# A change to a kernel

A Trainium2 kernel in Tile. Each change is traced through the code before it is run; then its result is given, and at the end why.

## The inputs

From the reference program:

~~~python
D_MODEL = 1024
BATCH = 1
SEQ = 1024
DEPTH = 1
GRID_W = 64
HEAD_DIM = 64
N_HEADS_DIL = 8
N_HEADS_NA = 8
WIDTH_DIL = N_HEADS_DIL * HEAD_DIM
WIDTH_NA = N_HEADS_NA * HEAD_DIM
DIL_PATTERNS = ((128, 1), (512, 4), (2048, 16))
QUERY_BLOCK = 64
NA_ROWS_MAX = 8
NA_COLS = 16
T5_BUCKETS = 32
T5_MAX_DISTANCE = 1024
D_FF = 2816
CONV_WIDTH = 3
RMS_EPS = 1e-6
IN_SPLITS = (WIDTH_DIL, WIDTH_DIL, WIDTH_DIL, WIDTH_NA, WIDTH_NA, WIDTH_NA, D_MODEL, D_MODEL)
IN_COLS = sum(IN_SPLITS)
kernel_name = "hybrid_dilated_neighbourhood_gated_encoder"
_drawn_inputs = setup_inputs
def setup_inputs(seed: int = 0) -> dict:
    key = jax.random.key(seed)
    ks = jax.random.split(key, 20)
    f32 = jnp.float32
    nrm = lambda k, shape, s: (jax.random.normal(k, shape, f32) * s)
    return {
        "x": nrm(ks[0], (BATCH, SEQ, D_MODEL), 1.0),
        "c": nrm(ks[1], (BATCH, D_MODEL), 1.0),
        "w_ada": nrm(ks[2], (DEPTH, D_MODEL, 6 * D_MODEL), D_MODEL ** -0.5),
        "b_ada": nrm(ks[3], (DEPTH, 6 * D_MODEL), 0.02),
        "g_mix": 1.0 + nrm(ks[4], (DEPTH, D_MODEL), 0.02),
        "w_in": nrm(ks[5], (DEPTH, D_MODEL, IN_COLS), D_MODEL ** -0.5),
        "rel_bias": nrm(ks[6], (T5_BUCKETS, N_HEADS_DIL), 0.5),
        "na_rpb": nrm(ks[7], (DEPTH, N_HEADS_NA, 2 * NA_ROWS_MAX - 1, 2 * NA_COLS - 1), 0.5),
        "w_branch_dil": nrm(ks[8], (DEPTH, WIDTH_DIL, D_MODEL), WIDTH_DIL ** -0.5),
        "w_branch_na": nrm(ks[9], (DEPTH, WIDTH_NA, D_MODEL), WIDTH_NA ** -0.5),
        "w_out": nrm(ks[10], (DEPTH, D_MODEL, D_MODEL), D_MODEL ** -0.5),
        "g_ffn": 1.0 + nrm(ks[11], (DEPTH, D_MODEL), 0.02),
        "w_up": nrm(ks[12], (DEPTH, D_MODEL, 2 * D_FF), D_MODEL ** -0.5),
        "conv_w": nrm(ks[13], (DEPTH, CONV_WIDTH, 2 * D_FF), CONV_WIDTH ** -0.5),
        "conv_b": nrm(ks[14], (DEPTH, 2 * D_FF), 0.01),
        "w_down": nrm(ks[15], (DEPTH, D_FF, D_MODEL), D_FF ** -0.5),
        "g_final": 1.0 + nrm(ks[16], (D_MODEL,), 0.02),
    }
def setup_inputs(seed=0):
    import zlib
    import numpy as np
    out = dict(_drawn_inputs(seed))
    spreads = {}
    factors = {'g_mix': 8.0, 'g_ffn': 4.053, 'conv_b': 21.502, 'g_final': 8.289}
    for name, (base, spread) in spreads.items():
        noise = np.random.default_rng([zlib.crc32(name.encode()), seed]).standard_normal(out[name].shape)
        drawn = base * np.exp(spread * noise) if base else spread * noise
        out[name] = __import__('jax').numpy.asarray(drawn.astype(out[name].dtype))
    for name, factor in factors.items():
        out[name] = (out[name] * factor).astype(out[name].dtype)
    return out
~~~

## The kernel

This version passes the check below. Parts that the changes do not touch are left out, as marked.

~~~python
import contextlib
import math
import itertools
import numpy as np
import concourse.bass as bass
from concourse import mybir
FT = mybir.dt.float32
FR = mybir.dt.float32r
AF = mybir.ActivationFunctionType
OP = mybir.AluOpType
PSUM = bass.MemoryType.PSUM
DRAM = bass.MemoryType.DRAM
S = 1024
D = 1024
KT = 8
FF = 22
# ... lines 17 to 19 left out
G = 3
NA_T0 = (0, 2, 6, 10)
NA_NC = (6, 8, 8, 6)
def hybrid_encoder(tc, xT, c, w_ada, small, w_in, w_v, p1_bias, p23_bias, na_bias, ln2_mult, ident, w_br, w_out,
                   w_up, w_down, out):
    nc = tc.nc
    act, dve, pool, pe, sp = nc.scalar, nc.vector, nc.gpsimd, nc.tensor, nc.sync
    const = tc.alloc_tile_pool(name="const", bufs=1)
    wpool = tc.alloc_tile_pool(name="w", bufs=2)
    dram = tc.alloc_tile_pool(name="scr", bufs=1, space=DRAM)
# ... lines 30 to 43 left out
    def split(raw, hi, lo, lo_eng):
        act.activation(hi, raw, AF.Copy)
        lo_eng.tensor_tensor(lo, raw, f(hi), OP.subtract)
    def w_load(src):
        raw = wpool.tile([128, KT, 128], FT, name="wraw")
        sp.dma_start(raw, src)
        return raw
    def w_split(raw, lo_eng):
        hi = wpool.tile([128, KT, 128], FR, name="whi")
        lo = wpool.tile([128, KT, 128], FR, name="wlo")
# ... lines 54 to 71 left out
    def rstd_of(pcol, n):
        r = wpool.tile([128, 64], FT, name="rs", bufs=2)
        dve.tensor_scalar(r[:, :n], pcol[:, :n], 1.0 / D, EPS, OP.mult, OP.add)
# ... lines 75 to 82 left out
    def h_tile(dtype=FR):
        return hpool.tile([128, 512], dtype, name="h", bufs=32)
    xpool = tc.alloc_tile_pool(name="xs", bufs=4, side="right", reuse_waits="tile")
    def x_tile():
        return xpool.tile([128, S], FT, name="x")
    va_s = dram.tile([S, 512], FT, name="vas")
    va_b = dram.tile([9, 128, 512], FT, name="vab")
    vb_c = dram.tile([S, 512], FT, name="vbc")
    va_f = va_b.rearrange("j p n -> (j p) n")
    vb_s = [va_s[0:384], va_s[384:896], va_f[0:512], va_f[512:896]]
    g_scr = dram.tile([16, 128, S], FT, name="gs")
    o_scr = [dram.tile([4, 128, S], FT, name=n) for n in ("oa", "ob")]
# ... lines 95 to 97 left out
    def t16(tag, dtype=FR):
# ... lines 99 to 110 left out
    def ada_rows(rows, n=KT):
        acc, out = (t[:, :rows[0].shape[1]] for t in (bank(6), small_tile()))
        last = min(n, KT - 1)
        for t in range(last + 1):
            dst = out if t == last else acc
            col = ones if t == n else cs[:, t:t + 1]
            if t == 0:
                dve.tensor_scalar(dst, rows[t], col, None, OP.mult)
            else:
                dve.scalar_tensor_tensor(dst, rows[t], col, acc, OP.mult, OP.add)
            yield out
    def ada_scaled(rows, n=0):
        for t in range(n, KT):
            act.activation(rows[t], rows[t], AF.Copy, scale=cs[:, t:t + 1])
# ... lines 125 to 153 left out
    def x_load(hf):
        x = []
        for kp in range(4):
            t = x_tile() if hf == 0 else wpool.tile([128, S], FT, name=("whi", "wlo")[kp % 2])
# ... lines 158 to 160 left out
    def normed(x, k, pb):
        dve.tensor_tensor(x[k], x[k], pb, OP.mult)
    def modulated(x, hf, k):
# ... lines 164 to 166 left out
        act.activation(hi, t, AF.Copy)
        return lambda: dve.tensor_tensor(lo, t, f(hi), OP.subtract)
# ... lines 169 to 171 left out
    def piece_bias(ks, pa):
# ... lines 173 to 176 left out
        dve.scalar_tensor_tensor(am1[:, ks], cc[0][:, 1], 1.0, g_mix[:, ks], OP.add, OP.mult)
    def raw_tile(br):
        return early.tile([128, 2, 512], FT, name="vraw", bufs=2) if br else \
            wpool.tile([128, 2, 512], FT, name="wraw")
# ... lines 181 to 187 left out
    def v_products(br, hf, k, banks, ts=range(4)):
# ... lines 189 to 195 left out
    def v_out(br, hf, banks):
        for t in list(banks)[::2]:
            vs = raw_tile(br)
            for i in range(2):
                act.activation(vs[:, i], banks[t + i], AF.Copy)
# ... lines 201 to 209 left out
    dve.tensor_tensor(cs, cs, sig, OP.mult)
    with tc.manual_schedule(engines={e.engine for e in (sp, act, dve, pool, pe)}):
        x = [x_load(0)]
        halves0 = ada_halves()
        pieces = [((0,), next(halves0))]
        sp.dma_start(sm, small)
        rows, raws = {}, [[v_load(br, 0) for br in range(2)]]
        pieces.append(((1,), next(halves0)))
        next(halves0, None)
        for j in range(1, 4):
            pieces.append(((2 * j, 2 * j + 1), ada_load(j, ("t0", "t1")[j % 2])))
            raws.append([v_load(br, j) for br in range(2)])
        x.append(x_load(1))
# ... lines 223 to 230 left out
        for k in range(KT):
# ... lines 232 to 235 left out
            else:
                accs.append(sq)
# ... lines 238 to 242 left out
        for _ in range(3):
            next(summed)
        through(ada_scaled(pieces[0][1], 6))
        r = wpool.tile([128, 64], FT, name="rs", bufs=2)
        dve.tensor_scalar(r[:, :4], pcol[:, :4], 1.0 / D, EPS, OP.mult, OP.add)
        act.activation(r[:, :4], r[:, :4], AF.Sqrt)
        next(summed)
# ... lines 250 to 260 left out
        act.activation(pbs, pb, AF.Copy)
# ... lines 262 to 269 left out
        for p, (ks, _) in enumerate(pieces):
# ... lines 271 to 275 left out
            for k in ks:
                low = modulated(x[0], 0, k)
                for _ in range(2):
                    next(summed)
# ... lines 280 to 314 left out
        scaled, summed = ada_scaled(rows[5]), ada_rows(rows[6])
        lows, qk_raw, ended = [], [], {}
        def second(k):
            if k < KT:
                normed(x[1], k, pb)
            if k > 1:
                lows.pop(0)()
                ended[6] = next(summed)
            if 0 < k <= KT:
                lows.append(modulated(x[1], 1, k - 1))
                ended[5] = next(scaled)
# ... lines 326 to 336 left out
        for k in range(KT):
            if k == 1:
                v_out(*old.pop())
# ... lines 340 to 367 left out
    dve.scalar_tensor_tensor(am2, ada[:, 32:40], 1.0, g_ffn, OP.add, OP.mult)
# ... lines 369 to 374 left out
    def qk_tiles(br, pr, ws=None):
        qt, kt = ((0, 4), (12, 16))[br]
        qs = [qkpool.tile([128, S], FR, name="qs") for _ in range(2)]
        ks = [qkpool.tile([128, S], FR, name="ks") for _ in range(2)]
        kl = [qkpool.tile([128, S], FR, name="kl") for _ in range(2)]
        qb = []
        def q_half(hf, w, p=None):
# ... lines 382 to 388 left out
            for i in range(2):
# ... lines 390 to 394 left out
                act.activation(d[a], pp[a], AF.Copy)
                dve.tensor_tensor(d[b], pp[a], f(d[a]), OP.subtract)
# ... lines 397 to 404 left out
        def q_blocks():
            for i in range(2):
                q = qkpool.tile([128, S], FR, name="qb", bufs=2)
                for r in range(4):
                    pool.tensor_scalar(q.rearrange("p (b r j) -> p r b j", b=8, r=4)[:, r],
                                       f(qs[i][:, 256 * r:256 * r + 256]).rearrange("p (b j) -> p b j", b=8), 1.0, None,
                                       OP.mult)
                qb.append(q)
        def k_half(hf, w, p=None):
# ... lines 414 to 417 left out
            for i in range(2):
# ... lines 419 to 424 left out
                act.activation(kh[a], pp[a], AF.Copy, scale=0.125)
                dve.scalar_tensor_tensor(ll[a], pp[a], 0.125, f(kh[a]), OP.mult, OP.subtract)
# ... lines 427 to 459 left out
    def v_tile(load, head, parts):
        vv = sm_pool.tile([128, 16, 128], FR, name="vv")
        lo = vv[:, :, 64:128]
        load(head, f(lo))
        for m, cs_ in parts:
            act.activation(vv[:m, cs_, 0:64], f(lo[:m, cs_]), AF.Copy)
            pool.tensor_tensor(lo[:m, cs_], f(lo[:m, cs_]), f(vv[:m, cs_, 0:64]), OP.subtract)
# ... lines 467 to 486 left out
    def finish_o(po, dst):
        act.activation(dst, po[64:128], AF.Copy)
# ... lines 489 to 495 left out
    def attend_dil(pr, qk, work):
        qs, ks, kl, qb = qk
        u = [work.tile([128, S], FT, name=n) for n in ("u1", "u23")]
        st = sm_pool.tile([128, 2, 4, 8], FT, name="st")
        for i in range(2):
            head = 2 * pr + i
            a = slice(64 * i, 64 * i + 64)
            bt, vv = early_inputs.pop(0) if early_inputs else dil_inputs(head)
# ... lines 504 to 510 left out
            def split_t(pt):
                th, tl = work.tile([128, 512], FR, name="th", bufs=3), work.tile([128, 512], FR, name="tl", bufs=3)
                act.activation(th, pt, AF.Copy)
                dve.tensor_tensor(tl, pt, f(th), OP.subtract)
                return th, tl
            for r in range(4):
                s = ps_l.tile([128, 512], FT, name="S")
# ... lines 518 to 543 left out
            for n, bs in enumerate(((0, 7), (1, 2), (3, 4), (5, 6))):
                s = ps_l.tile([128, 512], FT, name="S")
# ... lines 546 to 587 left out
        xs = work.tile([128, 2, 2, 8], FT, name="xs")
# ... lines 589 to 591 left out
        fa = work.tile([128, 2, 2, 8], FT, name="fa")
        fb = work.tile([128, 2, 2, 8], FT, name="fb")
        fl = work.tile([128, 2, 8], FT, name="fl")
        dve.tensor_tensor(fl, st[:, :, 0], xs[:, :, 0], OP.min)
        dve.tensor_tensor(fa[:, 0], fl, st[:, :, 0], OP.subtract)
        dve.tensor_tensor(fa[:, 1], fl, xs[:, :, 0], OP.subtract)
        act.activation(fa, fa, AF.Exp)
        dve.tensor_tensor(fb[:, 0], fa[:, 0], st[:, :, 1], OP.mult)
        dve.tensor_tensor(fb[:, 1], fa[:, 1], xs[:, :, 1], OP.mult)
        dve.tensor_tensor(fl, fb[:, 0], fb[:, 1], OP.add)
        dve.reciprocal(fl, fl)
        for g in range(2):
            dve.tensor_tensor(fa[:, g], fa[:, g], fl, OP.mult)
        fx = work.tile([128, 2, 8], FT, name="fx")
# ... lines 606 to 608 left out
        for g, fac in ((0, fa[:, 0]), (1, fx)):
            for z in range(2):
                fw = sm_pool.tile([128, 4, 2, 64], FT, name="P", bufs=5)
                act.activation(fw, fac[:, :, 4 * z:4 * z + 4].rearrange("p i b -> p b i")
                               .rearrange("p b (i o) -> p b i o", o=1).to_broadcast([128, 4, 2, 64]), AF.Copy)
# ... lines 614 to 617 left out
                dve.tensor_tensor(dst, dst, pt, OP.mult)
# ... lines 619 to 623 left out
    def attend_na(pr, qk, work):
        qs, ks, kl, qb = qk
        oT = work.tile([128, S], FT, name="u1")
        for i in range(2):
# ... lines 628 to 630 left out
            st = work.tile([128, 2, 8], FT, name="stb")
# ... lines 632 to 634 left out
            for cb in range(4):
# ... lines 636 to 640 left out
                for R in range(2):
                    s = ps_l.tile([128, 512], FT, name="S")
# ... lines 643 to 654 left out
                for R in range(2):
                    pp = P[:, R, :kn]
                    (pool, dve)[R].tensor_scalar(pp, pp, st[:, 1, 2 * cb + R:2 * cb + R + 1], None, OP.mult)
                pn[cb] = P
            for pair in ((0, 3), (1, 2)):
# ... lines 660 to 662 left out
                spots.append([(pair[0], 2, 0), (pair[0], 2, 1), (pair[1], 2, 0), (pair[1], 2, 1)])
                for sp4 in spots:
# ... lines 665 to 667 left out
                    th = work.tile([128, 512], FR, name="th", bufs=3)
                    tl = work.tile([128, 512], FR, name="tl", bufs=3)
                    act.activation(th[:m], pt[:m], AF.Copy)
                    dve.tensor_tensor(tl[:m], pt[:m], f(th[:m]), OP.subtract)
                    t3.append((th, tl))
# ... lines 673 to 681 left out
                for y, cb in enumerate(pair):
                    dst = oT[a].rearrange("p (r w t) -> p w r t", r=4, w=16)[:, :, :, 4 * cb:4 * cb + 4]
                    pv = po[:, 256 * y:256 * y + 256].rearrange("p (w r t) -> p w r t", w=16, r=4)
                    act.activation(dst, pv[64:128], AF.Copy)
                    dve.tensor_tensor(dst, pv[0:64], dst, OP.add)
        sp.dma_start(o_scr[1][pr], oT)
    def gate_tile(t):
        w = weights(w_in[24 + t], pool)
        for hf, cols in enumerate(halves):
# ... lines 691 to 693 left out
            act.activation(g, p, AF.Copy)
            sp.dma_start(g_scr[t][:, cols], g)
    gspool = tc.alloc_tile_pool(name="gs", bufs=2, side="right", reuse_waits="tile")
    with tc.tile_pool(name="at", bufs=2, reuse_waits="tile") as work:
        counts = (2, 2, 2, 2, 1, 1, 0, 6)
        for n in range(8):
            (attend_dil, attend_na)[n // 4](n % 4, qk, work)
# ... lines 701 to 717 left out
    mxpool = tc.alloc_tile_pool(name="mx", bufs=1, side="right", reuse_waits="tile")
    def half_tile(dtype=FT):
        return mxpool.tile([128, 512], dtype, name="x2", bufs=16)
    def load_x(src, hf, m):
        x = half_tile()
        sp.dma_start(x, src[m][:, halves[hf]])
        return x
    x2 = [[], []]
    mpool = tc.alloc_tile_pool(name="mg", bufs=1, side="right", reuse_waits="tile")
    ms = [mpool.tile([128, KT, S], FR, name=n) for n in ("mhi", "mlo")]
    def o_operands(br, tp):
        o = [tp.tile([128, 4, S], FR, name=f"o{br}{n}") for n in ("hi", "lo")]
        for hf in range(2):
# ... lines 731 to 738 left out
    with tc.tile_pool(name="gate", bufs=1, reuse_waits="tile") as work:
        sp_order.enter_context(tc.manual_schedule(engines={sp.engine}))
        w_raw = {m: w_load(w_br[m]) for m in range(2)}
        w_next = w_split(w_raw.pop(0), pool)
        o.append(o_operands(1, work))
        for m in range(KT):
            w = w_next
            w_raw[m + 2] = w_load(w_br[m + 2] if m + 2 < KT else w_out[m + 2 - KT])
            w_next = w_split(w_raw.pop(m + 1), pool)
            for hf in range(2):
                sg = []
                for br in range(2):
                    g = work.tile([128, 512], FT, name="g", bufs=8)
# ... lines 752 to 755 left out
                    dve.tensor_tensor(g, p, g, OP.mult)
                    sg.append(g)
                dve.tensor_tensor(sg[0], sg[0], sg[1], OP.add)
                split(sg[0], ms[0][:, m, halves[hf]], ms[1][:, m, halves[hf]], dve)
                x2[hf].append(half_tile())
                sp.dma_start(x2[hf][-1], xT[hf, m // 2][:, m % 2])
        sp_order.close()
    out_raw = [w_raw.pop(KT + 1)]
    opool.release()
    def operand(t, hi, lo, lo_eng):
        act.activation(hi, t, AF.Copy)
        lo_eng.tensor_tensor(lo, t, f(hi), OP.subtract)
# ... lines 768 to 773 left out
    def w_pair(n):
        return (wpool.tile([128, KT, 128], FR, name=t).rearrange("p (a b) m -> p a b m", a=2)[:, :, :n]
                for t in ("whi", "wlo"))
    def a_operands(raw, n, work, st, last=False, ws=None):
        a11, a12, a21, a22 = raw[0][:, 0], raw[0][:, 1], raw[1][:, 0], raw[1][:, 1]
        ws = big([128, 2, n, 128]) if ws is None else ws
        S2, S1 = ws[:, 0], ws[:, 1]
        pool.tensor_tensor(S1, a21, a22, OP.add)
        pool.tensor_tensor(S2, S1, a11, OP.subtract)
        pool.tensor_tensor(a21, a11, a21, OP.subtract)
        pair(st, raw[0], ("11", "12"), *w_pair(n))
        yield
        hi, lo = (work(t).tile([128, 2, n, 128], FR, name=t, bufs=3) for t in ("wsh", "wsl"))
        pair(st, ws, ("S2", "S1"), hi, lo)
        dve.tensor_tensor(a12, a12, S2, OP.subtract)
        yield
        hi, lo = (work(t).tile([128, 2, n, 128], FR, name=t, bufs=3) for t in ("wsh", "wsl"))
        pair(st, raw[1], ("S3", "22"), hi, lo)
        yield
        s4 = work("wsl").tile([128, 2, n, 128], FR, name="wsl", bufs=3) if last else big([128, 2, n, 128], FR)
        pair(st, raw[0][:, 1:2], ("S4",), s4[:, 0:1], s4[:, 1:2])
        yield
    class FirstParts:
# ... lines 797 to 799 left out
        def sums(self):
            self.ws = big([128, 2, 4, 128])
            pool.tensor_tensor(self.ws[:, 1], self.a21, self.a22, OP.add)
            pool.tensor_tensor(self.ws[:, 0], self.ws[:, 1], self.a11, OP.subtract)
        def third(self):
            pool.tensor_tensor(self.a21, self.a11, self.a21, OP.subtract)
        def fourth(self):
            pool.tensor_tensor(self.a12, self.a12, self.ws[:, 0], OP.subtract)
        def split11(self, eng):
            pair(self.st, self.raw[0], ("11", "12"), *w_pair(4), eng)
        def split_s(self, work):
            pair(self.st, self.ws, ("S2", "S1"), *(work.tile([128, 2, 4, 128], FR, name=t, bufs=3)
                                                   for t in ("wsh", "wsl")))
        def split_s3(self, rooms):
            pair(self.st, self.raw[1], ("S3", "22"), *rooms)
        def split_s4(self):
            s4 = big([128, 2, 4, 128], FR)
            pair(self.st, self.raw[0][:, 1:2], ("S4",), s4[:, 0:1], s4[:, 1:2])
    def products(st, n, moving, done, seq=range(7), spot=None, orders={}):
# ... lines 819 to 822 left out
        def tmp(x_):
            c[x_] = wide()
            return c[x_]
        for j in seq:
# ... lines 827 to 837 left out
            if j == 0:
                act.activation(tmp("t"), psum, AF.Copy)
# ... lines 840 to 856 left out
    def reserve(tile_pool, tags):
        for name, size, bufs in tags:
            tile_pool.tile([128, size // 4], FT, name=name, bufs=bufs)
    keep = tc.alloc_tile_pool(name="keep", bufs=1, reuse_waits="tile")
    reserve(keep, (("wc", 2048, 5), ("big", 4096, 9)))
    def wide(dtype=FT):
        return keep.tile([128, 512], dtype, name="wc", bufs=5)
    def big(shape, dtype=FT):
        return keep.tile(shape, dtype, name="big", bufs=9)
# ... lines 866 to 868 left out
    def moved(n, k, src, then=None):
        if n in dops:
            hi, lo = (t[:, k] for t in dops[n])
        else:
            hi, lo = (work1[n].tile([128, 512], FR, name=n + e, bufs=G) for e in "hl")
        copy = ps.tile([128, 512], FT, name="stage", tag=next(stages))
        act.activation(copy, src, AF.Copy)
        act.activation(hi, src, AF.Copy)
        dve.tensor_tensor(lo, copy, f(hi), OP.subtract)
# ... lines 878 to 880 left out
    def a_load(i):
        ra = big([128, S])
        sp.dma_start(ra, a_scr[i])
        return ra
    def b_operands(g0, mov):
# ... lines 886 to 888 left out
        t1 = [wide() for _ in range(G)]
        for k in range(G):
            b11, t2, b21, b22 = b[k]
            pool.tensor_tensor(t1[k], t2, b11, OP.subtract)
            pool.tensor_tensor(t2, b22, t1[k], OP.subtract)
        yield
        for n, src in (("B11", 0), ("T2", 1), ("T1", None), ("T3", 0), ("B21", 2), ("B22", 3), ("T4", 2)):
# ... lines 896 to 898 left out
            for k in range(G):
                b11, t2, b21, b22 = b[k]
                def then(copy):
                    if n == "T2":
                        dve.tensor_tensor(b11, copy, b11, OP.subtract)
                    if n == "B21":
                        dve.tensor_tensor(b21, copy, t2, OP.subtract)
                mov[n].append(moved(n, k, t1[k] if n == "T1" else b[k][src], then))
            yield
    def early_operand(k):
        lo = f(dops["B11"][1][:, k])
        sp.dma_start(lo, a_scr[k][:, :512])
        movs[0].setdefault("B11", []).append(moved("B11", k, lo))
# ... lines 912 to 920 left out
            yield
    def acc(m, hf, src):
        xx = x3[m, hf]
        dve.scalar_tensor_tensor(xx, src, ada[:, 40 + m:41 + m], xx, OP.mult, OP.add)
    jobs = [(g0, q) for g0 in range(0, 9, G) for q in range(4)]
    def down_load(g0, q):
        raw = []
        for i in range(2):
            r = wpool.tile([128, KT, 128], FT, name="wraw").rearrange("p (a b) m -> p a b m", a=2)[:, :, :G]
            sp.dma_start(r, w_down[q + 4 * i].rearrange("p (a b) m -> p a b m", a=2)[:, :, g0:g0 + G])
            raw.append(r)
        return raw
    oppools = [tc.alloc_tile_pool(name=n, bufs=1, reuse_waits="tile") for n in ("B11", "B21")]
    ops = {n: [p.tile([128, 4, 512], FR, name=n + e) for e in ("hi", "lo")] for n, p in zip(("B11", "B21"), oppools)}
    x_scr = dram.tile([KT, 128, S], FT, name="xs")
    a_scr = dram.tile([FF, 128, S], FT, name="as")
    shift2 = ada[:, 24:32]
    dshift = am1[:, :4]
    dve.tensor_tensor(dshift, shift2[:, 4:], shift2[:, :4], OP.subtract)
    def shifted(src, b, hi, lo):
        act.activation(hi, src, AF.Identity, bias=b)
        dve.scalar_tensor_tensor(lo, src, b, f(hi), OP.add, OP.subtract)
    def out_tile(hf, m, sqa, scaled):
        cols = halves[hf]
        w = out_w.pop()
        if hf + m < KT:
            out_w.append(w_split(out_raw.pop() if out_raw else w_load(w_out[(m + 1) % KT]), pool))
        p = ps.tile([128, 512], FT, name="pj", bufs=6)
        product(p, w, lambda k: [t[:, k, cols] for t in ms])
        xx = x2[hf][m]
        dve.scalar_tensor_tensor(xx, p, ada[:, 16 + m:17 + m], xx, OP.mult, OP.add)
        sp.dma_start(x_scr[m][:, cols], xx)
        sq = sqa if m == 0 else wide()
        if m == KT - 1 and hf == 0:
            dve.tensor_tensor(sq, xx, xx, OP.mult)
        else:
            act.activation(sq, xx, AF.Square)
        act.activation(scaled, xx, AF.Copy, scale=am2[:, m:m + 1])
        if 0 < m < KT - 1:
            (dve if hf and m > 2 else pool).tensor_tensor(sqa, sqa, sq, OP.add)
        return sq
    up_order = (*range(G, 12), *range(G), *range(12, FF))
    def up_load(t):
        raw = []
        for i in range(2):
            r = big([128, KT, 128]) if t in (0,) or t > 1 and t % 2 else wpool.tile([128, KT, 128], FT, name="wraw")
            sp.dma_start(r, w_up[up_order[t] + FF * i])
            raw.append(r.rearrange("p (a b) m -> p a b m", a=2))
        return raw
    raw = [big([128, 2, 512]) for _ in range(4)]
    m1 = [raw[k // 2][:, k % 2] for k in range(KT)]
    sqa = wide()
    out_w = [w_next]
    for m in range(KT):
        sq = out_tile(0, m, sqa, m1[m])
    pcol = ps.tile([128, 512], FT, name="pcol")
    add_sums(pcol, sqa, True, False)
    add_sums(pcol, sq, False, True)
    bc = bcast(rstd_of(pcol, 4), ps, "pbc")
    for k in range(KT):
        dve.tensor_tensor(m1[k], m1[k], bc, OP.mult)
        hi, lo = ops[("B11", "B21")[k // 4]]
        shifted(m1[k], shift2[:, k:k + 1], hi[:, k % 4], lo[:, k % 4])
    m2 = []
    sqa = wide()
    for m in range(KT - 1):
        m2.append(half_tile())
        out_tile(1, m, sqa, m2[m])
        if m == 3:
            raw = {0: up_load(0)}
        if m > 3:
            pool.tensor_tensor(m2[m - 4], m2[m], m2[m - 4], OP.subtract)
    sts = [{} for _ in range(FF)]
    raw[1] = up_load(1)
    first2 = [FirstParts(raw.pop(t), sts[t]) for t in range(2)]
    first2[0].sums()
    first2[0].third()
    first2[0].split11(dve)
    late_mm, late_others = contextlib.ExitStack(), contextlib.ExitStack()
    late_mm.enter_context(tc.manual_schedule(engines={pe.engine}))
# ... lines 1001 to 1007 stand in the diff
    for n in ("T2", "T1", "T3"):
        ops[n] = [oppool2.tile([128, 4, 512], FR, name=n + e) for e in ("hi", "lo")]
    oppool3 = tc.alloc_tile_pool(name="ops3", bufs=1, side="right", reuse_waits="tile")
    dops = {n: ops[n] for n in ("T2", "T1", "T3")}
    dops["B11"] = [oppool3.tile([128, G, 512], FR, name="B11" + e) for e in "hl"]
# ... lines 1013 to 1019 stand in the diff
            w0, w2 = conv[:, 0, t:t + 1], conv[:, 2, t:t + 1]
            def tap(dst, src, wt):
                dve.scalar_tensor_tensor(y[:, dst], src, wt, y[:, dst], OP.mult, OP.add)
            tap(slice(256, 768), ph[0], w0)
            tap(slice(768, 1024), ph[1][:, 0:256], w0)
            tap(slice(1, 256), ph[1][:, 256:511], w0)
            tap(slice(0, 256), ph[0][:, 256:512], w2)
            tap(slice(256, 768), ph[1], w2)
            tap(slice(768, 1023), ph[0][:, 1:256], w2)
        def up_products(t, st, seq=range(7)):
            u, ys = [{}, {}], {i: big([128, S]) for i in range(2) if t == FF - 1}
            def done(i, hf, src):
                u[i][hf] = src
# ... lines 1033 to 1064 stand in the diff
                    return j
        t2 = {}
        def staged(k):
            return ps.tile([128, 512], FT, name="stage", tag="pcol") if k == 1 else \
                ps.tile([128, 512], FT, name="pj", bufs=6)
        def copied(k):
            t2[k] = staged(k)
            act.activation(t2[k], m1[k], AF.Copy)
        def scaled(k):
            dve.tensor_tensor(m2[k], m2[k], bc, OP.mult)
        def t2_sum(k):
            dve.tensor_tensor(t2[k], t2[k], m2[k], OP.add)
            act.activation(ops["T2"][0][:, k], t2[k], AF.Identity, bias=shift2[:, 4 + k:5 + k])
# ... lines 1078 to 1086 stand in the diff
            dve.tensor_tensor(ops["T1"][1][:, k], t2[k], f(ops["T1"][0][:, k]), OP.subtract)
        def t3_high(k):
            act.activation(ops["T3"][0][:, k], m2[k], AF.Identity, bias=dshift[:, k:k + 1])
        def t3_low(k):
            dve.scalar_tensor_tensor(ops["T3"][1][:, k], m2[k], dshift[:, k:k + 1], f(ops["T3"][0][:, k]), OP.add,
                                     OP.subtract)
        def b22(k):
            late["B22"].append((half_tile(FR), half_tile(FR)))
            shifted(m2[4 + k], shift2[:, 4 + k:5 + k], *late["B22"][k])
        def t4_sum(k):
            pool.tensor_tensor(m1[4 + k], m1[4 + k], m1[k], OP.subtract)
        def t4(k):
            late["T4"].append((half_tile(FR), half_tile(FR)))
            operand(m1[4 + k], *late["T4"][k], pool)
        p0, p1 = first2
        copied(0)
        p0.split_s(work)
        pcol = ps.tile([128, 512], FT, name="pcol")
        add_sums(pcol, sqa, True, False)
        next(gens[0])
        add_sums(pcol, sq, False, True)
        r = rstd_of(pcol, 4)
        copied(1)
# ... lines 1110 to 1168 stand in the diff
        b22(1)
        advance(gens[0])
        b22(2)
        advance(gens[1])
        b22(3)
        raw[2] = up_load(2)
# ... lines 1175 to 1197 stand in the diff
            if 0 < t < FF - 2:
                raw[t + 2] = up_load(t + 2)
            if t < 2:
                continue
            if t < FF - 1:
                nxt = a_operands(raw.pop(t + 1), 4, lambda t: work, sts[t + 1], last=t + 2 == FF)
                next(nxt)
            for j in up_products(t, sts[t]):
                if j in (1, 2, 5):
                    next(nxt, None)
                if t == FF - 2 and j == 4:
                    early_operand(0)
                if t == FF - 2 and j == 6:
                    early_operand(1)
                if t == FF - 1 and j == 0:
                    early_operand(2)
                    more = b_operands(0, movs[0])
                    next(more)
                    next(more)
                if t == FF - 1 and j in (1, 2, 3):
                    next(more)
            if t == 2:
                late_mm.close()
    for p in oppools[::-1]:
        p.release()
    x3 = {}
    def x3_load(q):
        for m, hf in ((q + 4, 1), (q, 0), (q, 1), (q + 4, 0)):
            x3[m, hf] = load_x(x_scr, hf, m)
    work1 = {n: tc.alloc_tile_pool(name=n, bufs=1, reuse_waits="tile") for n in ("wsh", "wsl", "B21", "B22", "T4")}
    for n in ("wsh", "wsl"):
        reserve(work1[n], ((n, 3072, 3),))
    for n in ("B21", "B22", "T4"):
        reserve(work1[n], [(n + e, 2048, G) for e in "hl"])
    ends = {}
    sts = [{} for _ in jobs]
    first = a_operands(down_load(*jobs[0]), G, work1.get, sts[0], ws=first_ws)
    sp_order = contextlib.ExitStack()
    sp_order.enter_context(tc.manual_schedule(engines={sp.engine}))
    x3_load(0)
    for _ in range(4):
        with tc.high_priority(offset=500):
            next(first)
        next(more, None)
    for n, (g0, q) in enumerate(jobs):
        nxt = iter(())
        if n + 1 < len(jobs):
            nxt = a_operands(down_load(*jobs[n + 1]), G, work1.get, sts[n + 1])
        if n < 3:
            x3_load(n + 1)
        if n == 2:
            sp_order.close()
        if q == 2:
            more = b_operands(g0 + G, movs[g0 + G]) if g0 + G < 9 else end_operands(ends)
        for j in products(sts[n], G, lambda b, k: movs[g0][b][k], lambda i, hf, src: acc(q + 4 * i, hf, src)):
            if j in (0, 1, 2, 5):
                next(nxt, None)
            if q == 2 and j in (0, 3) or q == 3 and j >= 0:
                next(more)
    def end_weights(m):
        raw = wpool.tile([128, KT, 128], FT, name="wraw")
        sp.dma_start(raw[:, :4].rearrange("p (a b) m -> p a b m", a=2),
                     w_down[m].rearrange("p (a b) m -> p a b m", a=2)[:, :, 9:11])
        w = big([128, 2, 4, 128], FR)
        split(raw[:, :4], w[:, 0], w[:, 1], dve)
        return w[:, 0], w[:, 1]
    def end_norm(hf, cs, bc, m):
        xx = x3[m, hf][:, cs]
        dve.scalar_tensor_tensor(xx, xx, g_fin[:, m:m + 1], bc, OP.mult, OP.mult)
        sp.dma_start(out[m][:, halves[hf]][:, cs], xx)
    end_w = {m: end_weights(m) for m in range(2)}
    before = None
    with tc.manual_schedule(engines={dve.engine}):
        for hf, cs in ((0, slice(0, 512)), (1, slice(0, 256)), (1, slice(256, 512))):
            n = cs.stop - cs.start
            late = []
            for m in range(KT):
                if hf == 0 and m + 2 < KT:
                    end_w[m + 2] = end_weights(m + 2)
                p = ps.tile([128, 512], FT, name="pj", bufs=6)[:, :n]
                product(p, end_w[m], lambda i: [t[:, cs] for t in ends[hf, i]], n=4)
                xx = x3[m, hf][:, cs]
                dve.scalar_tensor_tensor(xx, p, ada[:, 40 + m:41 + m], xx, OP.mult, OP.add)
                if before and m >= 1:
                    end_norm(*before, m - 1)
                sq = wide()[:, :n]
# ... lines 1284 to 1288 left out
                else:
                    late.append(sq)
# ... lines 1291 to 1298 left out
        hf, cs, bc = before
        y = {m: wide().rearrange("p (t s) -> p t s", t=2) for m in range(0, KT, 2)}
        for m in range(KT):
            yy, xx = y[m // 2 * 2][:, m % 2], x3[m, hf][:, cs]
            if m < 8:
                dve.scalar_tensor_tensor(yy, xx, g_fin[:, m:m + 1], bc, OP.mult, OP.mult)
            else:
                act.activation(xx, xx, AF.Copy, scale=g_fin[:, m:m + 1])
                pool.tensor_tensor(yy, xx, bc, OP.mult)
# ... lines 1308 to 1333 left out
def _na_index():
    parts = []
    p = np.arange(128)[:, None]
    for cb in range(4):
        n = NA_NC[cb]
        for R in range(2):
# ... lines 1340 to 1345 left out
            parts.append(np.where(ok, idx, 15 * 31))
# ... lines 1347 to 1381 left out
def kernel(**inputs):
# ... lines 1383 to 1390 left out
    out = nc.dram_tensor("out", (KT, 128, S), FT, kind="ExternalOutput").ap()
# ... lines 1392 to 1394 left out
    yT = r.results[0]["out"].reshape(D, S)
    y = np.empty((1, S, D), yT.dtype)
    y[0, _POS] = yT.T
    return y
~~~

## The check

Each version is built for the chip and then run in the instruction-level simulator with its race detector on. The run must end, and the outputs must be finite and agree with the reference within bounds. A version can fail by a data race, a semaphore race, a deadlock, NaN or inf, wrong values, a read of memory that it has not written, or a refusal by the build. The simulator fills memory that was never written with NaN and refuses most reads of bytes that still belong to an earlier tile. Tile gives a tile its slot at its first write; tiles of one tag take their slots in the order in which the code first writes them, while other ready work may be reordered; a deadlock over slots is found when the kernel is built.

## Change 1, to the kernel above

~~~diff
--- before.py
+++ after.py
@@ -1001,7 +1001,7 @@
     late_others.enter_context(tc.manual_schedule(engines={act.engine, dve.engine, pool.engine}))
     first2[1].sums()
     first2[1].split11(pool)
-    m2.append(half_tile())
+    m2.append(wide())
     sq = out_tile(1, KT - 1, sqa, m2[KT - 1])
     mpool.release()
     oppool2 = tc.alloc_tile_pool(name="ops2", bufs=1, side="right", reuse_waits="tile")
@@ -1013,7 +1013,10 @@
     first_ws = oppool3.tile([128, 2, G, 128], FT, name="ws")
     late = {n: [] for n in ("B22", "T4")}
     with tc.tile_pool(name="up", bufs=2, reuse_waits="tile") as work:
-        held, convs = [], []
+        cins, taps, gelus, ends2 = {}, {}, {}, {}
+        def gated(t, ys):
+            dve.tensor_tensor(ys[0], ys[0], ys[1], OP.mult)
+            sp.dma_start(a_scr[up_order[t]], ys[0])
         def conv_in(y, t, hf, src):
             act.activation(y[:, halves[hf]], src, AF.Identity, bias=conv[:, 3, t:t + 1], scale=conv[:, 1, t:t + 1])
         def conv_taps(y, t, ph):
@@ -1033,32 +1036,29 @@
                 if len(u[i]) == 1 and t < 2:
                     return
                 if t < 2:
-                    convs.append(lambda: finish(i, hf))
+                    ys[i] = big([128, S])
+                    cins[t, i] = lambda: [conv_in(ys[i], up_order[t] + FF * i, n, u[i][n]) for n in range(2)]
+                    taps[t, i] = lambda: conv_taps(ys[i], up_order[t] + FF * i, u[i])
+                    gelus[t] = lambda: act.activation(ys[1], ys[1], AF.Gelu_apprx_tanh)
+                    ends2[t] = lambda: gated(t, ys)
                     return
                 with tc.high_priority(offset=-300 if t == FF - 1 else 0):
                     finish(i, hf)
             def finish(i, hf):
                 if i not in ys:
                     ys[i] = big([128, S])
-                for n in range(2) if t < 2 else (hf,):
-                    conv_in(ys[i], up_order[t] + FF * i, n, u[i][n])
+                conv_in(ys[i], up_order[t] + FF * i, hf, u[i][hf])
                 if len(u[i]) == 2:
                     conv_taps(ys[i], up_order[t] + FF * i, u[i])
                 if len(u[0]) + len(u[1]) == 4:
                     act.activation(ys[1], ys[1], AF.Gelu_apprx_tanh)
-                    if t == 0:
-                        held.append((t, ys))
-                        return
-                    for n, y in (*held, (t, ys)):
-                        dve.tensor_tensor(y[0], y[0], y[1], OP.mult)
-                        sp.dma_start(a_scr[up_order[n]], y[0])
-                    held.clear()
+                    gated(t, ys)
             spot, orders = None, {}
             if t < 2:
                 spot, orders = (lambda: ps.tile([128, 512], FT, name="stage", tag=("pcol", "pbc")[t])), {2: (0, 2, 3, 1)}
             return products(st, 4, lambda n, k: late[n][k] if n in late else (ops[n][0][:, k], ops[n][1][:, k]), done,
                             seq, spot, orders)
-        gens = [up_products(t, sts[t], (0, 4, 1, 3, 2, 5, 6)) for t in range(2)]
+        gens = [up_products(t, sts[t], (0, 4, 1, 3, 2, 6, 5)) for t in range(2)]
         def advance(g):
             for j in g:
                 if j >= 0:
@@ -1078,9 +1078,9 @@
         def t2_low(k):
             dve.scalar_tensor_tensor(ops["T2"][1][:, k], t2[k], shift2[:, 4 + k:5 + k], f(ops["T2"][0][:, k]), OP.add,
                                      OP.subtract)
+        def t2_kept(k):
+            act.activation(m1[k], t2[k], AF.Copy)
         def t1_sum(k):
-            act.activation(m1[k], t2[k], AF.Copy)
-            scaled(4 + k)
             dve.tensor_tensor(t2[k], m2[4 + k], t2[k], OP.subtract)
             act.activation(ops["T1"][0][:, k], t2[k], AF.Copy)
         def t1_low(k):
@@ -1110,59 +1110,68 @@
         advance(gens[0])
         bc = bcast(r, ps, "pbc")
         copied(2)
+        p1.third()
+        p1.split_s(work)
         scaled(0)
         t2_sum(0)
         scaled(1)
         t2_sum(1)
         advance(gens[1])
-        p1.split_s(work)
+        pool.tensor_tensor(m2[3], m2[7], m2[3], OP.subtract)
+        p0.split_s3([work.tile([128, 2, 4, 128], FR, name=t, bufs=3) for t in ("wsh", "wsl")])
         t2_low(0)
         scaled(2)
         t2_sum(2)
         t2_low(1)
         advance(gens[0])
         advance(gens[1])
-        pool.tensor_tensor(m2[3], m2[7], m2[3], OP.subtract)
-        p0.split_s3([work.tile([128, 2, 4, 128], FR, name=t, bufs=3) for t in ("wsh", "wsl")])
+        t2_kept(0)
+        scaled(4)
         t1_sum(0)
         t2_low(2)
         t1_low(0)
         copied(3)
         next(gens[0])
         next(gens[1])
-        p1.third()
         scaled(3)
         t3_high(0)
         t3_high(1)
         t3_low(0)
         t3_low(1)
+        p1.split_s3(w_pair(4))
         t2_sum(3)
         t3_high(2)
+        t3_high(3)
+        scaled(6)
         t2_low(3)
-        t3_high(3)
+        for k in (2, 3, 1):
+            t2_kept(k)
+        for k in (0, 2, 3, 1):
+            t4_sum(k)
         t3_low(2)
         advance(gens[0])
-        p1.split_s3(w_pair(4))
         t3_low(3)
         advance(gens[1])
         next(gens[0])
         next(gens[1])
-        p0.fourth()
-        p1.fourth()
         t1_sum(2)
-        p0.split_s4()
-        p1.split_s4()
-        t4_sum(0)
+        scaled(7)
         t1_low(2)
         t1_sum(3)
-        t4_sum(2)
+        scaled(5)
         t1_low(3)
-        t4_sum(3)
         t1_sum(1)
-        t4_sum(1)
+        t4(0)
+        t4(1)
         advance(gens[0])
         t1_low(1)
         advance(gens[1])
+        t4(2)
+        t4(3)
+        p0.fourth()
+        p1.fourth()
+        p0.split_s4()
+        p1.split_s4()
         next(gens[0])
         next(gens[1])
         b22(0)
@@ -1175,23 +1184,27 @@
         p2 = FirstParts(raw.pop(2), sts[2])
         p2.sums()
         p2.third()
-        for k in range(4):
-            t4(k)
-        next(gens[0])
-        next(gens[1])
         p2.split11(pool)
         advance(gens[0])
         advance(gens[1])
-        convs.pop(0)()
+        cins[0, 1]()
+        taps[0, 1]()
+        cins[1, 1]()
         p2.split_s(work)
+        advance(gens[0])
+        taps[1, 1]()
         p2.split_s3([work.tile([128, 2, 4, 128], FR, name=t, bufs=3) for t in ("wsh", "wsl")])
-        advance(gens[0])
-        convs.pop(0)()
+        advance(gens[1])
+        cins[0, 0]()
+        gelus[0]()
+        taps[0, 0]()
+        cins[1, 0]()
+        gelus[1]()
+        taps[1, 0]()
         p2.fourth()
         p2.split_s4()
-        advance(gens[1])
-        convs.pop(0)()
-        convs.pop(0)()
+        ends2[0]()
+        ends2[1]()
         late_others.close()
         for t in range(FF):
             nxt = iter(())
~~~

### Trace

1. The diff, hunk by hunk.
 - `m2[7]` becomes `wide()` (`keep` tag "wc", 5 buffers, [128,512] FT) instead of `half_tile()` ("x2", 16 buffers).
 - `held`/`convs` give way to `cins`, `taps`, `gelus`, `ends2` and `gated`. `ys[i]` ("big", 9 buffers) is created in `done` for `t < 2`.
 - The first two generators run (0,4,1,3,2,6,5) instead of (...,5,6).
 - `t1_sum` loses the m1 copy and `scaled(4 + k)`, which become `t2_kept` and explicit calls.
 - `p1.third`, `p1.split_s`, `p0.split_s3`, `p1.split_s3`, `t4_sum` and `t4` move earlier, while `fourth`/`split_s4` move later. These touch wsh/wsl, whi/wlo, big and x2.
 - One `next(gens[..])` pair is removed, and the conv work is spread between the last advances.

2. Does `m2[7]` in "wc" find and keep a slot? Suppose slots rotated strictly: `sqa` would be tile 0, `sq` for m=1..7 tiles 1..7, and tile 5 would need the slot of `sqa`. `sqa` is still accumulated through m=6 and read by `add_sums`, so the unchanged first half would already block. Slots are therefore taken as they become free. In `out_tile(1, 7)`, `sq` is written first and then `scaled`, so `sqa`, `sq` and `m2[7]` make 3 of 5. `sqa` and `sq` end at the two `add_sums`. `m2[7]` lives until `b22(3)`.

3. How many product temporaries sit beside it? The printed `tmp("t")` at j=0 takes one per generator; lines 840 to 856 are left out. The recurrence implied by the operand names is P1, then U2=P1+P6, U3=U2+P7, U4=U2+P5. It can be carried by two SBUF tiles per generator, since the spot bank and the pj banks can hold finished outputs. Two generators then hold 4, and `m2[7]` makes 5 of 5. That fits exactly, but the hidden lines decide it, so a residual deadlock risk stays.

4. Why the move, and does x2 close? `m2[0..6]` hold 7 slots. `t4(0)` and `t4(1)` take 4, making 11 even if none is free. At the end of `t4(3)` there are 8 T4 tiles plus `m2[4..6]`, which is 11; `m2[0..3]` ended at their `t3_low`. `b22(0)` makes 13. `b22(1)` can reuse `m2[4]`. At `b22(3)`, T4 8 + earlier B22 6 = 14, and two more make 16. Its source `m2[7]` lies outside x2, and `m2[6]` was last read in `b22(2)`. No tile waits on its own reader.

5. Are the values of `m2` scaled once and in time? `pool.tensor_tensor(m2[3], m2[7], m2[3], ...)` now stands after `scaled(0)` and `scaled(1)` but before `scaled(3)` and `scaled(7)`, so both operands are unscaled. `scaled(4)` precedes `t1_sum(0)`, `scaled(6)` precedes `t1_sum(2)`, `scaled(7)` precedes `t1_sum(3)`, and `scaled(5)` precedes `t1_sum(1)`. Each runs once, and all four precede `b22`.

6. Does T4 keep its meaning? `t2_kept(0)` follows `t2_sum(0)` and precedes `t1_sum(0)`, which overwrites `t2[0]`. `t2_kept` for 2, 3, 1 follows `t2_sum(3)` and stands before `t1_sum(2)`. `copied(k)` had already read `m1[k]`. `t4_sum(k)` subtracts after each copy. Its operands are SBUF tiles, so pool may use them. The bias enters only in the T2 activations, so the kept value is the same as before.

7. The advances, counted for `gens[0]` after the change: A1 before `bc`, A2 after `t2_low(1)`, A3 after `t3_low(2)`, A4 before `t1_low(1)`, A5 after `b22(1)`, A6 after `p2.split11`, A7 after `p2.split_s`. That is seven, for 0,4,1,3,2,6,5. The removed `next` is only the partial step before A6, since `advance` skips negative yields. Operands: T2 is complete before A3, T3 before the `next` ahead of A4, T1 before the `next` ahead of `b22(0)`. All four T4 pairs and the "22" split exist before A6, and B22 and S4 exist before A7. Swapping 5 and 6 matches what is ready.

8. Could a dictionary key be missing? The operand order B11,T2,T1,T3,B21,B22,T4 pairs j=6 with T4·A22, which completes the second row, i=1; j=5 completes i=0. After both A6, `cins[0,1]` and `cins[1,1]` exist. `cins[0,0]` is called after A7(0) and `cins[1,0]` after A7(1). The lambdas capture `i` of their own `done` call, and `ys` and `u` of their own `up_products` call. `taps[t,1]` precedes `gelus[t]`, and both `taps[t,0]` precede `ends2[t]`. The gated product therefore reads finished tiles, and the store follows it.

9. Slots of the moved splits. wsh/wsl: p0 S, p1 S and p0 S3 fill 3 buffers. `p2.split_s` waits for p0's S, last used at j=2 (A5), and `p2.split_s3` for p1's S, also done by then. `p1.split_s3(w_pair(4))` needs the whi/wlo slot of p0's 11/12. j=0 and j=4 are the only users and belong to A1 and A2, both already issued; the old A3 in between was not needed. `p2.split11` takes the slot of p1's 11/12, freed by A2(1).

10. "big": four m1 tiles, two raw tiles and two `ws` make 8. `p0.split_s4` takes at most the ninth. By then `m1[0..3]` are dead after `t4_sum`, and `m1[4..7]` are dead after `t4`. That leaves room for p1's S4, p2's `ws` and the four `ys`. `up_load(2)` reuses the two "wraw" tiles of p1, whose last readers `split_s3` and `split_s4` precede it.

11. PSUM: holding i=1 sources until `taps[1,1]` across A7(0) could starve pj. A count under the step 3 reading gives two first outputs, two j=6 outputs and two j=5 outputs, six of six, with the j=2 outputs in pcol and pbc. `t2[1]` in pcol ends at `t1_low(1)`, issued before A5. A7(0) needs no bank that `taps[1,1]` reads, so it does not wait for `taps[1,1]`. DVE and ScalarE reads of one bank need ordering; the Trainium skill on Tile-independent PSUM rules names bank × quadrant collisions as errors, and these accesses all go through tracked tiles.

12. Later x3 loads now may wait for other T4/B22 tiles. Those are read only by PE products that need nothing from the x3 DMAs, so no circle forms.

13. Forecast: no printed line yields a fault. The riskiest new access is `m2[7]` in the five-slot "wc" until `b22(3)`. It is closed by the free-slot reasoning of step 2 and the count of four temporaries, the latter partly resting on left-out lines. A deadlock is the main alternative. A pass is expected.

Verdict before the run: it passes the check (chance of passing: 80 in 100).

### Result

The version passed the check. It also gave the right result on a Trainium2 chip.

## Why change 1 passed

A near version deadlocked:

~~~text
DeadlockException: Deadlock detected!
Tile wraw_8820 (needed by I-8821, InstDMACopy from kernel.py::967) is waiting for a slot of tag 'wraw' (without tag= or offset=, a tile's tag is its name) of pool 'w' (bufs=2); all of that tag's slots are held by wraw_8697, wraw_8699.
Tile x2_8694 (needed by I-8696, InstTensorScalarPtr from kernel.py::942) is waiting for a slot of tag 'x2' (without tag= or offset=, a tile's tag is its name) of pool 'mx' (bufs=16); all of that tag's slots are held by x2_8373, x2_8610, x2_8611, x2_8614, x2_8615, x2_8635, x2_8636, x2_8639, x2_8640, x2_8665, x2_8666, x2_8669, x2_8670, x2_8681, x2_8682, x2_8693.
[cut]
~~~

From that version to this one:

~~~diff
--- before.py
+++ after.py
@@ -1002,5 +1002,5 @@
     first2[1].sums()
     first2[1].split11(pool)
-    m2.append(half_tile())
+    m2.append(wide())
     sq = out_tile(1, KT - 1, sqa, m2[KT - 1])
     mpool.release()
~~~

The place that could most easily break is the x2 tag (16 buffers) at `b22(3)`. Before it, T4 holds 8 tiles and B22 holds 6, so 14 are live. `late["B22"].append((half_tile(FR), half_tile(FR)))` takes two more, which makes exactly 16.

`shifted(m2[4 + k], ...)` reads `m2[7]` twice: in the activation that writes hi, and in the DVE `scalar_tensor_tensor` that writes lo. With `m2.append(wide())` that source sits in "wc" and x2 just fits.

The near version differs only by `half_tile()` there. Its message lists 16 holders. The likely match is x2_8373 as `m2[7]`, eight T4 tiles (x2_8610 to x2_8640), six B22 tiles (x2_8665 to x2_8682) and x2_8693 as the last hi. The lo tile x2_8694 waits for a slot for I-8696, the very instruction that must finish reading `m2[7]`. The "wraw" wait behind it is likely a consequence.

The rule comes from the message: a tile's first write needs a free slot of its tag. The code supplies the counts. The build succeeded and the run passed, so "wc" had room for `m2[7]`; its hidden temporaries cannot be counted from the printed lines. The chip result was also right.

The trace in hindsight. Step 4 decided it: 8 + 6 + 2 = 16, with the source outside x2.

Step 6 is false: "The bias enters only in the T2 activations". `t2_low`, `t3_high`, `t3_low` and `b22` add shifts too; none writes the kept `t2`, so its conclusion stands.

Step 12 is false: "read only by PE products". The DVE or Pool instruction that writes each lo tile also reads `f(hi)`.

Step 3's count of four temporaries, step 11's PSUM count and step 8's row pairing rested on left-out lines or a guess. The pass settles that no slot deadlock or missing key exists, not those exact counts.

To carry over. When a tile moves to another tag or a split moves in time, count the live tiles of the old tag at the last allocation, and check whether the instruction that waits for a slot is itself the last reader of a holder; then check room in the new tag.
